# A change to a kernel

A Trainium2 kernel in raw Bass. Each change is traced through the code before it is run; then its result is given, and at the end why.

## The inputs

From the reference program:

~~~python
D_MODEL = 1024
BATCH = 1
SEQ = 512
DEPTH = 2
HEAD_DIM = 64
ROPE_THETA = 10000.0
Q_BLOCK = 128
A_HEADS = 8
A_KV_HEADS = 2
A_WINDOW = 128
B_HEADS = 4
IDX_HEADS = 4
IDX_DIM = 64
IDX_TOPK_MAX = 256
IDX_W_SCALE = (IDX_HEADS * IDX_DIM) ** -0.5
C_HEADS = 4
C_NOPE = 64
C_ROPE = 32
C_V = 64
C_Q_RANK = 256
C_KV_RANK = 128
A_Q = A_HEADS * HEAD_DIM
A_KV = A_KV_HEADS * HEAD_DIM
B_Q = B_HEADS * HEAD_DIM
B_KV = HEAD_DIM
IDX_Q = IDX_HEADS * IDX_DIM
IN_SPLITS = (A_Q, A_KV, A_KV, B_Q, B_KV, B_KV, IDX_Q, IDX_DIM, IDX_HEADS, C_Q_RANK, C_KV_RANK, C_ROPE)
IN_COLS = A_Q + 2 * A_KV + B_Q + 2 * B_KV + IDX_Q + IDX_DIM + IDX_HEADS + C_Q_RANK + C_KV_RANK + C_ROPE
MIX_WIDTH = A_HEADS * HEAD_DIM + B_HEADS * HEAD_DIM + C_HEADS * C_V
N_EXPERTS = 16
N_GROUPS = 4
EXPERTS_PER_GROUP = N_EXPERTS // N_GROUPS
TOP_K = 2
D_EXPERT = 256
DEEPNORM_ALPHA = (2 * DEPTH) ** 0.25
DEEPNORM_BETA = (8 * DEPTH) ** -0.25
LN_EPS = 1e-5
RMS_EPS = 1e-6
N_A_LAYERS = DEPTH // 2
def setup_inputs(seed=0):
    out = dict(first_inputs(seed))
    for name, value in second_inputs(seed + 1).items():
        if name != "x":
            out[name + "_2"] = value
    return out
def setup_inputs(seed=0):
    import zlib
    import numpy as np
    out = dict(_drawn_inputs(seed))
    spreads = {}
    factors = {'attn_sinks': 6.903, 'c_q_norm_g': 8.0, 'c_kv_norm_g': 8.0}
    for name, (base, spread) in spreads.items():
        noise = np.random.default_rng([zlib.crc32(name.encode()), seed]).standard_normal(out[name].shape)
        drawn = base * np.exp(spread * noise) if base else spread * noise
        out[name] = __import__('jax').numpy.asarray(drawn.astype(out[name].dtype))
    for name, factor in factors.items():
        out[name] = (out[name] * factor).astype(out[name].dtype)
    return out
~~~

## The kernel

This version passes the check below. Parts that the changes do not touch are left out, as marked.

~~~python
from contextlib import ExitStack
import numpy as np
import concourse.bass as bass
from concourse import mybir
F32, F32R, I32 = mybir.dt.float32, mybir.dt.float32r, mybir.dt.int32
ALU = mybir.AluOpType
ACT = mybir.ActivationFunctionType
AX = mybir.AxisListType
P, T, D, L = 128, 512, 1024, 2
KD = D // P
NT = T // P
HD = 64
ALPHA = float((2 * L) ** 0.25)
LN_EPS, RMS_EPS = 1e-5, 1e-6
TOPK = 128
E, TOKG = 16, 4
RING = 2
SLOT = 12 * P + 32
GK = 11
MASKED = -1.0e30
CAUSAL = -1.0e38
TAKEN = -3.0e38
J_ROPE, N_ROPE, J_UP, J_OUT, N_JOBS = 6, 11, 17, 18, 18 + 8
A_ROPE, A_UP, A_OUT, A_ROUTER, A_MOE, N_ACC = 6, 17, 25, 33, 34, 42
UNITS = 64
UNITS_D = 64 * 1
NTILES = 7
SLOTS = NTILES * P
STEPS = 4 * NTILES
M_SLOT, M_UNITS = 1024, 6
C_IOTA, C_UPPER, C_ONES, C_COL = 0, SLOTS, SLOTS + P, SLOTS + 2 * P
C_THR, C_BASE, C_STEP, C_TILE = C_COL + NTILES, C_COL + NTILES + 3, C_COL + NTILES + 7, C_COL + NTILES + 11
C_COLS = C_TILE + 3
W_FULL, W_KR, W_VA, W_VB, W_UP, W_DOWN = KD * P, KD * 64, KD * P, KD * 68, 12 * P, GK * P
# ... lines 35 to 41 stand in the diff
def build_program(nc, a, out):
    keys_dram = [nc.dram_tensor(f"keys_scratch_{n}", (P, KD * T), F32R, kind="Internal").ap() for n in ("hi", "lo")]
    with ExitStack() as ctx:
        cursor = [(nc.sbuf_base + 63) // 64 * 64]
        def sb(name, shape, dt=F32):
            size = int(np.prod(shape[1:])) * 4
            t = nc.alloc_sbuf_tensor_at(name, shape, dt, offset=cursor[0])
            cursor[0] += (size + 31) // 32 * 32
            assert cursor[0] <= nc.sbuf_usable_end, name
            return t
        def flat(t):
            return t[:, :, :].rearrange("p k t -> p (k t)")
        def one(ap, i):
            return ap[bass.ds(i, 1)].rearrange("a p n -> (a p) n")
        x = sb("x", [P, KD, T])
        at_xs_hi = cursor[0]
        xs_hi = sb("xs_hi", [P, KD, T], F32R)
        at_xs_lo = cursor[0]
        xs_lo = sb("xs_lo", [P, KD, T], F32R)
        at_stage = cursor[0]
        stage = sb("w_stage", [P, RING, SLOT])
        at_w_hi = cursor[0]
        w_hi = sb("w_hi", [P, RING, SLOT], F32R)
        at_w_lo = cursor[0]
        w_lo = sb("w_lo", [P, RING, SLOT], F32R)
# ... lines 67 to 91 left out
        qc, kc, krope = sb("q_c", [P, 4, T]), sb("k_c", [P, 4, T]), sb("k_rope", [P, T])
# ... lines 93 to 140 left out
        ht_hi, ht_lo = over(at_xs_hi, "h_turned_hi", [P, 2, 256], F32R, 12288), over(at_xs_lo, "h_turned_lo", [P, 2, 256], F32R, 12288)
# ... lines 142 to 160 left out
        ps = ctx.enter_context(nc.psum_tensor("ps", [P, 8, T], F32))
        STAT, RB, MB = 2, 3, 4
        sem = lambda name: ctx.enter_context(nc.semaphore(name))
        const_landed, layer_landed, late_landed = sem("const_landed"), sem("layer_landed"), sem("late_landed")
        mask_landed = sem("mask_landed")
        w_landed = [sem(f"w_landed{s}") for s in range(RING)]
        w_hi_done = sem("w_hi_done")
        w_split = sem("w_split")
        acc_full = sem("acc_full")
        acc_free = [sem(f"acc_free{b}") for b in range(RING)]
# ... lines 171 to 177 left out
        kr_ready, kr_copied = sem("kr_ready"), sem("kr_copied")
# ... lines 179 to 201 left out
        ht_full, ht_hi_done, ht_split = sem("h_turned_full"), sem("h_turned_hi_done"), sem("h_turned_split")
# ... lines 203 to 211 left out
        JL, AL = N_JOBS // 2, N_ACC // 2
        SECOND = ["ffn0", "pool", "ffn1", "ffn2", "dilated", "ffn3"]
        PAIRS = {"f": 30, "p": 12, "d": 22}
        JS = {n: L * JL + sum(PAIRS[m[0]] for m in SECOND[:i]) for i, n in enumerate(SECOND)}
        AS = {n: L * AL + JS[n] - L * JL for n in SECOND}
# ... lines 217 to 225 left out
        def batches():
# ... lines 227 to 234 left out
            for qt in range(NT):
                yield dict(sinks=False, tiles=slice(6, 8), at=qt * P, units=[
                    dict(q=qc[0:96, h, qt * P:qt * P + P], keys=[(kc[0:96, h, 0:qt * P + P], 0)],
# ... lines 238 to 260 left out
        BA, UD = list(batches()), [list(units_d(e)) for e in range(2)]
# ... lines 262 to 268 left out
        def hold(eng, sem_, value):
            eng.wait_ge(sem_, value)
            eng.sem_inc(waited, 1)
        block = ctx.enter_context(nc.Block())
        @block.sync
        def _(sp):
            def load(jp, s, n, src):
                sp.wait_ge(w_split, 2 * jp + s + 1)
                sp.dma_start(stage[:, s, 0:n], src).then_inc(w_landed[s], 16)
            for s in range(2):
# ... lines 279 to 281 left out
                load(0, s, W_FULL, a["w_in"][4 + FIRST[s][1]])
# ... lines 283 to 287 left out
            for l in range(L):
                j = l * JL
# ... lines 290 to 293 left out
                def first_weights(i):
                    kind, n = FIRST[i]
# ... lines 296 to 298 left out
                    load(j + i // 2, i % 2, F_SIZE[kind], src)
# ... lines 300 to 304 left out
                sp.wait_ge(w_split, RING + 2 * (j + JL))
# ... lines 306 to 313 left out
                def gate_up_weights(st, i):
                    if st > 0:
                        sp.wait_ge(gu_lo, l * 4 * STEPS + 4 * (st - 1) + 2 * i + 2)
                    src = a["w_gu"][bass.ds(group_of(st // 4) * 16 + (l * 64 + st % 4 * 4), 4), :, 512 * i:512 * i + 512]
                    sp.dma_start(gu_stage[i][:, :, :], src.rearrange("c p n -> p c n")).then_inc(gu_landed[i], 16)
                def down_weights(st, i):
                    if st > 0:
                        sp.wait_ge((dn_lo, dn_lo_pool)[i], l * STEPS + st)
# ... lines 322 to 329 left out
                for st in range(STEPS):
                    for i in range(2):
                        if st + 2 < STEPS:
                            gate_up_weights(st + 2, i)
                    for i in range(2):
                        if st + 1 < STEPS:
                            down_weights(st + 1, i)
                sp.wait_ge(gu_lo, 4 * STEPS * (l + 1))
                for s in range(2):
                    if s == 1:
                        sp.wait_ge(dn_lo_pool, STEPS * (l + 1))
                    load(j + JL, s, W_FULL, one(a["w_in"], 15 + 4 + FIRST[s][1]) if l == 0 else one(a["next_in"], 2 + s))
            for name in SECOND:
# ... lines 343 to 353 left out
                elif name == "pool":
# ... lines 355 to 373 left out
                        qk(p2, 1)
                    with sp.Fori(0, 4) as i:
                        for s in range(2):
                            load(j + 18 + i, s, 4 * P, one(a["d_out"], 2 * i + s))
            for m in range(0, KD, 2):
                sp.wait_ge(y_final, m + 2)
                sp.dma_start(out[:, m * T:(m + 2) * T], x[:, m:m + 2, :].rearrange("p k t -> p (k t)")).then_inc(out_stored, 16)
            sp.wait_ge(out_stored, 64)
        @block.gpsimd
        def _(pool):
            nc.gpsimd.memset(ones[:, :], 1.0).then_inc(consts_made, 1)
            nc.gpsimd.memset(pick[:, :], 0.0)
            pool.drain()
            for i in range(8):
                nc.gpsimd.memset(pick[:, 9 * i:9 * i + 1], 1.0).then_inc(consts_made, 1)
            def add_up(n0, values=None):
                for m in range(1, KD - 2):
                    hold(pool, sq_ready, n0 + m + 1)
                    if values is not None:
                        nc.gpsimd.tensor_tensor(sum1[:, :], values[:, 0, :] if m == 1 else sum1[:, :], values[:, m, :], ALU.add)
# ... lines 394 to 402 stand in the diff
                                                (C_STEP, -P, 4, T - P, 0), (C_TILE, 1, 3, 1, 0)):
                    nc.gpsimd.iota(dc[:, at:at + n], [[step, n]], base=base, channel_multiplier=rows,
                                   allow_small_or_imprecise_dtypes=True)
                nc.gpsimd.memset(dc[:, C_ONES:C_ONES + P], 1.0)
                pool.drain().then_inc(dc_made, 1)
                for st in range(STEPS):
                    pool.wait_ge(dn_hi, 2 * (l * STEPS + st) + 2)
                    nc.gpsimd.tensor_tensor(m_lo[5][:, :], dn_stage[1][:, :], m_hi[5][:, :].bitcast(F32), ALU.subtract).then_inc(dn_lo_pool, 1)
                add_up(l * 16 + 8, x)
            add_up(SQ["ffn0"])
            hold(pool, place_free, L + 1)
            pool.dma_start(dcol[:, :], a["dcol"]).then_inc(pos_landed, 16)
            pool.dma_start(sum1[:, :].bitcast(I32).rearrange("p (a t) -> p a t", a=1), a["pos"].partition_broadcast(P)).then_inc(pos_landed, 16)
            for name in ("ffn0_out", "pool", "pool_out", "ffn1", "ffn1_out", "ffn2"):
                add_up(SQ[name])
            for i, ms in enumerate(KEY_TILES):
                hold(pool, hk_split, ms[-1] + 1)
                for t, d in ((hs_hi, keys_dram[0]), (hs_lo, keys_dram[1])):
                    pool.dma_start(d[:, ms[0] * T:(ms[-1] + 1) * T], t[:, GK - KD + ms[0]:GK - KD + ms[-1] + 1, :]
                                   .rearrange("p k t -> p (k t)")).then_inc(hk_stored[i], 16)
            for i in range(len(KEY_TILES)):
                hold(pool, hk_stored[i], 32)
            add_up(SQ["ffn2_out"])
            hold(pool, acc_full, 2 * (AS["ffn2"] + 30))
# ... lines 427 to 429 left out
            hold(pool, place_free, L + 3)
# ... lines 431 to 434 left out
        def _(pe):
# ... lines 436 to 439 left out
            def begin(jp, s, ap, b):
                pe.wait_ge(w_split, 2 * jp + s + 1 + RING)
                pe.wait_ge(acc_free[b], ap + 1)
            def job(jp, s, ap, b, hi, lo, K=KD, M=P, waits=None, before=None, order=None):
                begin(jp, s, ap, b)
                for i, k in enumerate(order or range(K)):
# ... lines 446 to 449 left out
                    last = three(ps[0:M, b, :], w_hi[:, s, k * M:k * M + M], w_lo[:, s, k * M:k * M + M],
# ... lines 451 to 556 left out
            def moe(l, c):
                gu0, st0 = l * 4 * STEPS, l * STEPS
# ... lines 559 to 605 left out
                def gate_up(st, u):
                    pe.wait_ge(gu_lo, gu0 + 4 * st + u + 1)
                    tile, b = st // 4, st % 2
                    for k in (2 * u, 2 * u + 1):
                        at, w = slice(k * P, k * P + P), slice((k % 2) * P, (k % 2) * P + P)
                        last = three(ps[:, b, :], xg_hi[:, tile, at], xg_lo[:, tile, at], parts(m_hi[u])[:, :, w], parts(m_lo[u])[:, :, w],
                                     k == 0, k == KD - 1)
                    last.then_inc(gu_used, 1)
                def turn_h(st):
                    pe.wait_ge(h_done, st0 + st + 1)
                    for f in range(2):
                        last = pe.transpose(ps[:, 2 + st % 2, f * P:f * P + P], h_slot[:, st % 2, f * P:f * P + P], ident[:, :])
                    last.then_inc(ht_full, 1)
                def down(st):
                    tile, e = st // 4, st % 4
                    if e == 0 and tile >= 2:
                        pe.wait_ge(ys_split, l * NTILES + tile - 1)
                    pe.wait_ge(ht_split, st0 + st + 1)
                    for i in range(2):
                        pe.wait_ge((dn_lo, dn_lo_pool)[i], st0 + st + 1)
                        for f in range(2):
                            at = slice(f * P, f * P + P)
                            last = three(ps[:, 4 + 2 * (tile % 2) + i, :], ht_hi[:, st % 2, at], ht_lo[:, st % 2, at],
                                         parts(m_hi[4 + i])[:, :, at], parts(m_lo[4 + i])[:, :, at],
                                         e == 0 and f == 0, e == 3 and f == 1)
                        last.then_inc(dn_used, 1)
                pe.wait_ge(xg_by_act, 2 * (l * KD + KD))
                pe.wait_ge(xg_by_dve, 2 * (l * KD + KD))
# ... lines 634 to 644 stand in the diff
                def back(m, tiles):
                    for i in tiles:
                        if i == NTILES - 1:
                            pe.wait_ge(ys_split, (l + 1) * NTILES)
                        for half in (xg_hi, xg_lo):
                            last = pe.matmul(ps[:, m % 2, :], half[:, i, m * P:m * P + P], selt[:, i, :],
                                             start=i == 0 and half is xg_hi, stop=i == NTILES - 1 and half is xg_lo)
                    if NTILES - 1 in tiles:
                        last.then_inc(acc_full, 1)
                pe.wait_ge(selt_ready, (l + 1) * NTILES)
                pe.wait_ge(ys_split, (l + 1) * NTILES - 1)
                for m in range(KD):
                    pe.wait_ge(acc_free[m % 2], c + 17 + m // 2 + 1)
                    if m < 2:
                        back(m, range(NTILES - 1))
                    else:
                        back(m, range(NTILES))
                    if m == 1:
                        back(0, [NTILES - 1])
                        back(1, [NTILES - 1])
                norm_sums(l * 16 + 8, x)
            pe.wait_ge(consts_made, 9)
            for l in range(L):
                j, c = l * JL, l * AL
# ... lines 669 to 678 left out
                for i in range(17):
                    job(j + i // 2, i % 2, c + i // 2, i % 2, xs_hi, xs_lo, M={"kr": 64, "vb": 68}.get(FIRST[i][0], P),
# ... lines 681 to 693 left out
                pe.wait_ge(w_split, 2 * (j + 8) + 2 + RING)
                for i in range(4):
                    pe.wait_ge(acc_free[(i + 1) % 2], c + 8 + (i + 1) // 2 + 1)
                    for k in range(2):
# ... lines 698 to 700 left out
                        last = three(ps[:, (i + 1) % 2, :], w_hi[:, 1, m:m + P], w_lo[:, 1, m:m + P],
# ... lines 702 to 704 left out
                for i in range(2):
                    pe.wait_ge(acc_free[(i + 1) % 2], c + 10 + (i + 1) // 2 + 1)
                    m = 8 * P + i * P
                    three(ps[:, (i + 1) % 2, :], w_hi[:, 1, m:m + P], w_lo[:, 1, m:m + P],
                          cs_hi[:, 2, :], cs_lo[:, 2, :], True, True).then_inc(acc_full, 1)
                for i in range(2):
                    pe.wait_ge(acc_free[(i + 1) % 2], c + 11 + (i + 1) // 2 + 1)
                    for t in (2 * i, 2 * i + 1):
                        last = three(ps[:, (i + 1) % 2, 256 * (t % 2):256 * (t % 2) + 256],
                                     cs_hi[:, 2, t * P:t * P + P], cs_lo[:, 2, t * P:t * P + P],
                                     w_hi[:, 1, 10 * P:12 * P], w_lo[:, 1, 10 * P:12 * P], True, True)
# ... lines 716 to 720 left out
                pe.wait_ge(kr_copied, l * 4 + 4)
                attend(l)
                def mixed(k):
                    if k == 0:
                        pe.wait_ge(ot_split, l * BATCHES + 8)
                    if k == 4:
                        hold(pe, ot_split, l * BATCHES + BATCHES)
# ... lines 728 to 738 left out
                hold(pe, logits_copied, l + 1)
# ... lines 740 to 776 left out
            def dilated():
                j, c = JS["dilated"], AS["dilated"]
                def two_pairs(p2):
                    n_rope, n_unit, n_v = L * N_ROPE + p2 * 12, L * UNITS + p2 * 16, p2 * 6
                    for e in range(2):
                        jp, cp = j + p2 * 9 + 6 * e, c + p2 * 9 + 6 * e
                        if p2 + e > 0:
                            pe.wait_ge(o_split, p2 * 16 + 8 * e)
                        for i in range(6):
                            if p2 + e + i == 0:
                                first_jobs("dilated", j, c)
                            elif p2 + e > 0 or i > 1:
# ... lines 789 to 791 left out
                                job(jp + i // 2, i % 2, cp + i // 2, i % 2, hi, lo)
                        for i in range(7 if e == 0 else 0):
                            if i < 6:
                                job(jp + 3 + i // 2, i % 2, cp + 3 + i // 2, i % 2, ks_hi, ks_lo)
# ... lines 796 to 815 left out
        def _(act):
            copy = lambda o, i: nc.scalar.activation(o, i, ACT.Copy)
            def split(jp, s, n, free_at=None):
                act.wait_ge(w_landed[s], 16 * jp + 16)
                if free_at is not None:
                    act.wait_ge(acc_full, free_at)
                copy(w_hi[:, s, 0:n], stage[:, s, 0:n]).then_inc(w_hi_done, 1)
# ... lines 823 to 843 left out
            def rotate(c2, b, full):
                act.wait_ge(acc_full, c2 + 1)
                for h in range(4):
                    last = copy(rot[32 * h:32 * h + 32, b, :], ps[32 * (h ^ 1):32 * (h ^ 1) + 32, b, :])
                last.then_inc(rot_ready, 1)
            def attend(l):
# ... lines 850 to 864 left out
                for n in range(N + 6):
                    if n + 2 < N:
                        exps(n + 2)
                    if n < N:
# ... lines 869 to 872 left out
                        copy(probt[:, n % 2, 0:W], ps[:, 4 + n % 2, 0:W]).then_inc(pt_copied, 1)
                    if n - 5 in LAST:
                        B = LAST.index(n - 5)
# ... lines 876 to 878 left out
                        copy(xs_hi[:, ba["tiles"], ba["at"]:ba["at"] + P],
                             ps[:, 0, 0:nt * P].rearrange("p (a n) -> p a n", n=P)).then_inc(ot_hi_done, 1)
            def attend_wide(U, c0, hi_of):
# ... lines 882 to 888 left out
                for n in range(N + 1):
# ... lines 890 to 892 left out
                    if m >= 0:
                        act.wait_ge(o_full, c0 + m + 1)
                        copy(hi_of(U[m]), ps[U[m]["row"]:U[m]["row"] + 64, m % 2, 0:P]).then_inc(o_hi_done, 1)
                    if n < N:
# ... lines 897 to 900 left out
                        copy(dprobt[:, 0:W], ps[:, 6:8, :].rearrange("p b t -> p (b t)")[:, 0:W]).then_inc(pt_copied, 1)
            def silu_pair(jp, ap, n, s0, s1):
                split(jp + 1, 0, s0, 2 * ap + 1)
                act.wait_ge(gate_scaled, n + 1)
                nc.scalar.activation(sg[:, :], tmp[:, 0, :], ACT.Silu).then_inc(sg_ready, 1)
                split(jp + 1, 1, s1, 2 * ap + 2)
            def down_squares(n0, j1, c1, n_w, n_next, Y=y):
                with act.Fori(0, 3) as i:
                    for s in range(2):
                        split(j1 + i, s, n_w, 2 * (c1 + i) + s + 1)
                        act.wait_ge(acc_free[s], c1 + 2 + i)
                        square(n0 + 2 * i + s, s, Y[:, bass.ds(2 * i + s, 1), :])
                if n_next is not None:
                    split(j1 + 3, 0, n_next, 2 * (c1 + 3) + 1)
# ... lines 915 to 917 left out
                if n_next is not None:
                    split(j1 + 3, 1, n_next, 2 * (c1 + 3) + 2)
            def moe(l):
                gu0, st0 = l * 4 * STEPS, l * STEPS
                def hi(st, u):
                    act.wait_ge(gu_landed[u // 2] if u < 4 else dn_landed[u - 4], 16 * (st0 + st + 1))
                    if st > 0 and u < 4:
                        act.wait_ge(gu_used, gu0 + 4 * (st - 1) + u + 1)
                    if st > 0 and u >= 4:
                        act.wait_ge(dn_used, 2 * (st0 + st - 1) + u - 3)
                    copy(parts(m_hi[u]), staged(u)).then_inc(gu_hi if u < 4 else dn_hi, 1)
# ... lines 929 to 932 left out
                for t in range(NT):
                    act.wait_ge(xt_full, l * NT + t + 1)
                    b = 4 + 2 * (t % 2)
                    copy(xt_hi[:, t, :], ps[:, b:b + 2, :].rearrange("p b t -> p (b t)")).then_inc(xt_hi_done, 1)
                for u in range(3):
                    hi(0, u)
                act.wait_ge(gates_ready, l + 1)
                copy(g_hi[:, :], rt[:, 0, :]).then_inc(g_hi_done, 1)
                by_tile = lambda ap: ap.rearrange("p (a n) -> p a n", n=P)
                for k in range(KD):
                    b, at = 4 * (k % 2), slice(k * P, k * P + P)
                    act.wait_ge(xg_full, 4 * (l * KD + k) + 1)
                    copy(xg_hi[:, 0:NT, at], by_tile(ps[:, b, :])).then_inc(xg_by_act, 1)
                    act.wait_ge(xg_full, 4 * (l * KD + k) + 4)
                    copy(xg_lo[:, NT:NTILES, at], by_tile(ps[:, b + 3, 0:SLOTS - T])).then_inc(xg_by_act, 1)
                hi(0, 3)
                act.wait_ge(gt_full, l + 1)
                copy(gt2[:, 0:T], ps[0:E, 0, :])
                copy(gt2[:, T:SLOTS], ps[0:E, 1, 0:SLOTS - T]).then_inc(gt_copied, 1)
                act.wait_ge(row_full, l + 1)
                copy(slot_row[:, :], ps[:, 3, :]).then_inc(row_copied, 1)
                hi(0, 4)
                hi(0, 5)
                for u in range(4):
# ... lines 957 to 967 stand in the diff
                    if st + 1 < STEPS:
                        silu(st + 1)
                        hi(st + 1, 4)
                        hi(st + 1, 5)
                    if st % 4 == 3:
                        tile = st // 4
                        b = 4 + 2 * (tile % 2)
                        act.wait_ge(dn_used, 2 * (st0 + st) + 2)
                        copy(xg_hi[:, tile, :], ps[:, b:b + 2, :].rearrange("p b t -> p (b t)")).then_inc(ys_hi_done, 1)
            for m in range(KD):
                if m % 4 == 0:
                    act.wait_ge(x_landed[m // 4], 16)
                copy(xs_hi[:, m, :], x[:, m, :]).then_inc(xs_hi_done, 1)
                if m % 4 == 3:
                    split(0, m // 4, W_FULL)
            act.wait_ge(const_landed, 144)
            copy(wr_hi[:, :], wr[:, :]).then_inc(wr_hi_done, 1)
            for l in range(L):
                j, c = l * JL, l * AL
# ... lines 987 to 994 left out
                for i in range(17):
                    kind, n = FIRST[i]
                    if i + 2 < 18:
                        split(j + (i + 2) // 2, i % 2, F_SIZE[FIRST[i + 2][0]], 2 * c + i + 1)
                    else:
                        split(j + 9, 0, W_FULL, 2 * c + 17)
                    if kind == "head":
                        rotate(2 * c + i, i % 2, True)
                    elif kind == "c":
                        act.wait_ge(acc_full, 2 * c + i + 1)
                        copy(cfeat[:, n, :], ps[:, i % 2, :]).then_inc(c_copied, 1)
                        act.drain().then_inc(acc_free[i % 2], 1)
                    elif kind in ("va", "vb"):
                        N = P if kind == "va" else 68
                        act.wait_ge(acc_full, 2 * c + i + 1)
                        copy(rot[0:N, i % 2, :], ps[0:N, i % 2, :]).then_inc(v_evacuated, 1)
                        act.drain().then_inc(acc_free[i % 2], 1)
                    for at, m, N, o, bank in ((4, 0, 68, vb, 6), (9, 1, P, va, 5)):
                        if i == at:
                            act.wait_ge(v_turned, 2 * l + m + 1)
                            copy(flat(o), ps[:, bank, 0:NT * N]).then_inc(act_copied, 1)
# ... lines 1016 to 1018 left out
                    if i == 13:
                        for n in range(3):
                            act.wait_ge(c_tile, 3 * l + n + 1)
                            copy(cs_hi[:, n, :], cfeat[:, n, :]).then_inc(c_hi_done, 1)
                for i in range(4):
                    act.wait_ge(acc_full, 2 * c + 18 + i)
                    copy(qc[0:64, i, :], ps[0:64, (i + 1) % 2, :]).then_inc(act_copied, 1)
                for i in range(2):
                    act.wait_ge(acc_full, 2 * c + 22 + i)
                    copy(kc[0:64, 2 * i, :], ps[0:64, (i + 1) % 2, :]).then_inc(act_copied, 1)
                    copy(kc[0:64, 2 * i + 1, :], ps[64:128, (i + 1) % 2, :]).then_inc(act_copied, 1)
                    act.drain().then_inc(acc_free[(i + 1) % 2], 1)
                for i in range(2):
                    act.wait_ge(acc_full, 2 * c + 24 + i)
                    copy(vc[:, 2 * i:2 * i + 2, :].rearrange("p a b -> p (a b)"), ps[:, (i + 1) % 2, :]).then_inc(act_copied, 1)
                    act.drain().then_inc(acc_free[(i + 1) % 2], 1)
                split(j + 9, 1, W_FULL, 2 * c + 25)
                attend(l)
                for m in range(KD):
                    if m < 6:
                        split(j + 10 + m // 2, m % 2, W_FULL, 2 * (c + 12) + m + 2)
# ... lines 1040 to 1043 left out
                copy(gates_t[:, :], ps[0:E, 1, :]).then_inc(logits_copied, 1)
# ... lines 1045 to 1048 left out
                for m in range(KD):
                    if m in (2, 4):
                        split(j + JL, m // 2 - 1, W_FULL)
# ... lines 1052 to 1054 left out
            def dense(name, last=False):
# ... lines 1056 to 1058 left out
                for g in range(2):
                    jg, c_g, n_g = j + 15 * g, c + 15 * g, 22 * n + GK * g
                    i0 = 0
                    if name == "ffn2" and g == 0:
                        i0 = len(KEY_TILES)
                        for i in range(i0):
                            silu_pair(jg + i, c_g + i, n_g + i, W_FULL, W_FULL)
                            for m in KEY_TILES[i]:
                                act.wait_ge(hk_ready, m + 1)
                                copy(by_class(hs_hi[:, GK - KD + m, :], True), by_class(y[:, m, :])).then_inc(hk_hi_done, 1)
# ... lines 1069 to 1071 left out
                    if g == 0:
                        with act.Fori(0, 3) as i:
                            for s in range(2):
                                split(jg + 12 + i, s, W_DOWN, 2 * (c_g + 11 + i) + s + 1)
                        for s in range(2):
                            split(jg + 15, s, W_FULL, 2 * (c_g + 14) + s + 1)
# ... lines 1078 to 1086 left out
            for m in range(8):
                n_w = W_FULL if m < 6 else 2 * P
                split(j + 1 + m // 2, m % 2, n_w, 2 * c + m + 1)
                act.wait_ge(c_tile, 3 * L + m + 1)
                copy(po_hi[:, m, :], tmp[:, m % 2, :]).then_inc(k_hi_done, 1)
            for m in range(8):
                n_w = 2 * P if m < 6 else W_FULL
                split(j + 5 + m // 2, m % 2, n_w, 2 * c + 8 + m + 1)
                act.wait_ge(tile_ready, 8 * (1 + 2 * L) + m + 1)
                copy(xs_hi[:, m, :], tmp[:, m % 2, :]).then_inc(xs_hi_done, 1)
# ... lines 1097 to 1102 left out
            with act.Fori(0, 2) as p2:
                for e in range(2):
                    jp, cp = j + p2 * 9 + 6 * e, c + p2 * 9 + 6 * e
                    for i in range(6):
                        split(jp + 1 + i // 2, i % 2, W_FULL, 2 * cp + i + 1)
                        rotate(2 * cp + i, i % 2, True)
                    for i in range(7 if e == 0 else 0):
                        if i < 6:
                            act.wait_ge(acc_full, 2 * cp + 7 + i)
                            copy(rot[:, i % 2, :], ps[:, i % 2, :]).then_inc(v_evacuated, 1)
                            act.drain().then_inc(acc_free[i % 2], 1)
                            split(jp + 4 + i // 2, i % 2, W_FULL, 2 * cp + 7 + i)
                        if i >= 1:
                            act.wait_ge(v_turned, 2 * L + p2 * 6 + i)
                            copy(dv[:, :, P * (i - 1):P * i],
# ... lines 1118 to 1123 left out
        def _(v):
            V = nc.vector
            tt, ts, stt = V.tensor_tensor, V.tensor_scalar, V.scalar_tensor_tensor
            def split(jp, s, n):
                v.wait_ge(w_hi_done, 2 * jp + s + 1)
                tt(w_lo[:, s, 0:n], stage[:, s, 0:n], w_hi[:, s, 0:n].bitcast(F32), ALU.subtract).then_inc(w_split, 1)
            def norm_columns(n, kind, n0, half=False):
# ... lines 1131 to 1136 left out
                if kind == "ln":
# ... lines 1138 to 1141 left out
                    stt(var[:, 0:4], ps[:, STAT, 0:4], 1.0 / D, t[:, 0:4], ALU.mult, ALU.subtract)
                    v.drain()
                    ts(var[:, 0:4], var[:, 0:4], LN_EPS, None, ALU.add)
                elif kind == "rms":
# ... lines 1146 to 1167 left out
            def norm(n, kind, n0, half=False, meanwhile=None):
# ... lines 1169 to 1171 left out
                hold(v, rb_full, n + 1)
            def layer_norm(n, f, src, n0, meanwhile=None):
                norm(n, "ln", n0, meanwhile=meanwhile)
                for i in range(KD + 3):
# ... lines 1176 to 1179 left out
                    if i >= 3:
                        m = i - 3
                        v.wait_ge(xs_hi_done, 8 * f + m + 1)
                        tt(xs_lo[:, m, :], x[:, m, :], xs_hi[:, m, :].bitcast(F32), ALU.subtract).then_inc(xs_ready, 1)
# ... lines 1184 to 1191 left out
            def top_round(work):
                v.drain()
                V.max(max8[:, :], work)
                v.drain()
                V.match_replace(work, max8[:, :], work, TAKEN)
            def attend(l, rounds):
                c0, N = l * UNITS, len(UN)
                def mask_scores(n):
# ... lines 1200 to 1203 left out
                    hold(v, s_full, c0 + n + 1)
# ... lines 1205 to 1207 left out
                    if un["last"] and BA[un["B"]]["sinks"]:
                        s_ = un["B"] % 2
                        v.drain()
                        tt(sink_e[:, s_, :], nmax[:, s_, :], nsink[:, :], ALU.subtract).then_inc(sink_in, 1)
                def normalise(B):
                    ba, s_ = BA[B], B % 2
                    nh = len(ba["units"])
                    v.wait_ge(p_exp, c0 + LAST[B] + 1)
                    total = sums_a[:, s_, 0:nh]
                    if ba["sinks"]:
                        v.wait_ge(sink_done, l * NT + B + 1)
                        tt(total, total, sink_e[:, s_, :], ALU.add)
                        v.drain()
                    V.reciprocal(rinv[:, s_, 0:nh], total)
# ... lines 1222 to 1225 left out
                    r = rinv[:, s_, 0:nh]
                    if ba["sinks"]:
                        o, src = (ap.rearrange("p (t h d) -> p t h d", t=4, h=2) for ap in (rows_o[:, s_, :], ps[:, 6 + s_, :]))
                        r = r.rearrange("p (h t) -> p t h", h=2).unsqueeze(3).to_broadcast([P, 4, 2, 64])
                    else:
                        o, src = (ap[:, 0:256].rearrange("p (h d) -> p h d", h=4) for ap in (rows_o[:, s_, :], ps[:, 6 + s_, :]))
                        r = r.unsqueeze(2).to_broadcast([P, 4, 64])
                    tt(o, src, r, ALU.mult).then_inc(rows_ready, 1)
                def low(B):
                    ba = BA[B]
                    nt = ba["tiles"].stop - ba["tiles"].start
                    at = (ba["tiles"], slice(ba["at"], ba["at"] + P))
                    v.wait_ge(ot_hi_done, l * BATCHES + B + 1)
                    tt(xs_lo[:, at[0], at[1]], ps[:, 0, 0:nt * P].rearrange("p (a n) -> p a n", n=P),
                       xs_hi[:, at[0], at[1]].bitcast(F32), ALU.subtract).then_inc(ot_split, 1)
                for n in range(2):
                    mask_scores(n)
                for n in range(N + 8):
                    if n + 2 < N:
# ... lines 1245 to 1253 stand in the diff
                            ts(work, work, TAKEN * 0.99, MASKED, ALU.is_gt, ALU.mult)
                        v.drain()
                    if n - 7 in LAST:
                        low(LAST.index(n - 7))
            def attend_wide(U, c0, hi_of, lo_of):
                N, d0 = len(U), c0 - L * UNITS
                def mask_scores(n):
                    b, W, bank = n % D_RING, U[n]["W"], D_BANKS[n % 2]
                    if n >= D_RING:
                        v.wait_ge(pt_full, c0 + n - D_RING + 1)
                    hold(v, s_full, c0 + n + 1)
                    src = ps[:, bank:bank + 2, :].rearrange("p b t -> p (b t)")[:, 0:W]
                    V.tensor_tensor_reduce(dprob[:, b, 0:W], src, mask_d[:, U[n]["mask"], :], -U[n]["scale"], 3.0e38, ALU.add, ALU.min,
                                           col[:, b, 0:1]).then_inc(masked, 1)
                mask_scores(0)
                for n in range(N + 1):
                    if n < N:
                        b, W = n % D_RING, U[n]["W"]
                        v.wait_ge(p_exp, c0 + n + 1)
# ... lines 1273 to 1278 left out
                    if m >= 0:
                        v.wait_ge(o_hi_done, d0 + m + 1)
                        tt(lo_of(U[m]), ps[U[m]["row"]:U[m]["row"] + 64, m % 2, 0:P], hi_of(U[m]).bitcast(F32),
                           ALU.subtract).then_inc(o_split, 1)
# ... lines 1283 to 1289 left out
            def out_tiles(j1, c1, n_w, more, Y, add, tile=None):
                tile = tile or out_tile
                with v.Fori(0, 3) as i:
                    for s in range(2):
                        split(j1 + i, s, n_w)
                        tile(c1 + i, s, 2 * i + s, Y, add)
                if more:
                    split(j1 + 3, 0, W_FULL)
# ... lines 1298 to 1349 left out
            def row_low(l, t):
                b = 4 + 2 * (t % 2)
                v.wait_ge(xt_hi_done, l * NT + t + 1)
                tt(xt_lo[:, t, :], ps[:, b:b + 2, :].rearrange("p b t -> p (b t)"), xt_hi[:, t, :].bitcast(F32),
                   ALU.subtract).then_inc(xt_split, 1)
# ... lines 1355 to 1393 left out
            def experts(l):
                gu0, st0 = l * 4 * STEPS, l * STEPS
                gate = rt[:, 4, 0:4 * NTILES]
                def lo(st, u):
                    if u < 4:
                        v.wait_ge(gu_hi, gu0 + 4 * st + u + 1)
                    else:
                        v.wait_ge(dn_hi, 2 * (st0 + st) + 1)
                    tt(parts(m_lo[u]), staged(u), parts(m_hi[u]).bitcast(F32), ALU.subtract)\
                        .then_inc(gu_lo if u < 4 else dn_lo, 1)
                def hidden_slot(st):
                    v.wait_ge(silu_done, st0 + st + 1)
                    by_f = lambda t: t[:, st % 2, :].rearrange("p (f n) -> p f n", f=2)
                    stt(by_f(h_slot), by_f(sg_slot), gate[:, st:st + 1], gate_or_up(st, 1), ALU.mult, ALU.mult).then_inc(h_done, 1)
                v.wait_ge(g_hi_done, l + 1)
                tt(g_lo[:, :], rt[:, 0, :], g_hi[:, :].bitcast(F32), ALU.subtract).then_inc(g_split, 1)
                for u in range(3):
                    lo(0, u)
                by_tile = lambda ap: ap.rearrange("p (a n) -> p a n", n=P)
                for k in range(KD):
                    b, at = 4 * (k % 2), slice(k * P, k * P + P)
                    v.wait_ge(xg_full, 4 * (l * KD + k) + 2)
                    ts(xg_lo[:, 0:NT, at], by_tile(ps[:, b + 1, :]), 1.0, None, ALU.mult).then_inc(xg_by_dve, 1)
                    v.wait_ge(xg_full, 4 * (l * KD + k) + 3)
                    ts(xg_hi[:, NT:NTILES, at], by_tile(ps[:, b + 2, 0:SLOTS - T]), 1.0, None, ALU.mult).then_inc(xg_by_dve, 1)
                lo(0, 3)
                v.wait_ge(gs_full, l + 1)
                V.tensor_reduce(gate.rearrange("p (a j) -> p a j", j=4),
                                ps[:, 2, 0:NTILES * E].rearrange("p (a g j) -> p a j g", g=4, j=4), AX.X, ALU.add)
                v.drain()
                lo(0, 4)
                for u in range(4):
# ... lines 1426 to 1437 stand in the diff
                    if st + 1 < STEPS:
                        hidden_slot(st + 1)
                        lo(st + 1, 4)
                    if 1 <= st <= NTILES:
                        if st == 1:
                            v.wait_ge(row_copied, l + 1)
                        ts(selt[:, st - 1, :], slot_row[:, :], dc[:, C_COL + st - 1:C_COL + st], None, ALU.is_equal).then_inc(selt_ready, 1)
                    if st % 4 == 3:
                        tile = st // 4
                        b = 4 + 2 * (tile % 2)
                        v.wait_ge(ys_hi_done, l * NTILES + tile + 1)
                        tt(xg_lo[:, tile, :], ps[:, b:b + 2, :].rearrange("p b t -> p (b t)"), xg_hi[:, tile, :].bitcast(F32),
                           ALU.subtract).then_inc(ys_split, 1)
            def scale_gate(ap):
                v.wait_ge(acc_full, 2 * ap + 1)
                tt(tmp[:, 0, :], ps[:, 0, :], rstd[:, :], ALU.mult).then_inc(acc_free[0], 1)
                v.drain().then_inc(gate_scaled, 1)
            def hidden(ap, n, k):
                v.drain()
                v.wait_ge(acc_full, 2 * ap + 2)
# ... lines 1458 to 1465 left out
                tt(hs_lo[:, bass.ds(k, 1), :], h3, hs_hi[:, bass.ds(k, 1), :].bitcast(F32), ALU.subtract).then_inc(h_ready, 1)
            v.sem_inc(w_split, RING)
            for b in range(RING):
# ... lines 1469 to 1472 left out
            for m in range(KD):
                v.wait_ge(xs_hi_done, m + 1)
                tt(xs_lo[:, m, :], x[:, m, :], xs_hi[:, m, :].bitcast(F32), ALU.subtract).then_inc(xs_ready, 1)
                if m % 4 == 3:
                    split(0, m // 4, W_FULL)
            v.wait_ge(const_landed, 144)
            v.wait_ge(wr_hi_done, 1)
            tt(wr_lo[:, :], wr[:, :], wr_hi[:, :].bitcast(F32), ALU.subtract).then_inc(wr_ready, 1)
            for l in range(L):
                j, c = l * JL, l * AL
                v.wait_ge(layer_landed, l * 48 + 48)
                ts(nsink[:, :], nsink[:, :], -1.0, None, ALU.mult)
                cos, sin = tabs[:, 0:1, :], tabs[:, 1:2, :]
                def index_sum(n):
                    qt, h = IX[n]
                    work, src, wcol = maskb[:, qt, 0:(qt + 1) * P], rl[:, n % 2, 0:(qt + 1) * P], vb[:, qt, 64 + h:65 + h]
                    if n == 0:
                        v.wait_ge(act_copied, l * COPIES + 1)
                        V.tensor_copy(maskb[:, 0, 0:P], mask_c[:, 3 * P:T])
                    v.drain()
                    v.wait_ge(ix_relu, l * len(IX) + n + 1)
                    if h == 0:
                        ts(work, src, wcol, None, ALU.mult).then_inc(ix_used, 1)
                    else:
                        stt(work, src, wcol, work, ALU.mult, ALU.add).then_inc(ix_used, 1)
                    if h == 3:
                        v.drain()
                        stt(work, mask_c[:, (3 - qt) * P:T], CAUSAL / MASKED, work, ALU.mult, ALU.add)
                rounds = [maskb[:, qt, 0:(qt + 1) * P] for qt in range(1, NT) for i in range(TOPK // 8)]
# ... lines 1502 to 1510 stand in the diff
                        n_rope += 1
                    elif kind == "c":
                        v.wait_ge(c_copied, 3 * l + n + 1)
                        tt((sum2[:, :], sq[:, 0, :], sum1[:, :])[n], cfeat[:, n, :], cfeat[:, n, :], ALU.mult)
                        if n == 1:
                            v.drain()
                            tt(sum2[:, :], sum2[:, :], sq[:, 0, :], ALU.add)
                        if n == 2:
                            v.drain().then_inc(stat_in, 1)
                    elif kind == "kr":
                        v.wait_ge(acc_full, 2 * c + i + 1)
                        tt(krope[64:96, :], ps[0:32, 1, :], tabc[0:32, :], ALU.mult)
                        tt(tmp[64:96, 1, :], ps[32:64, 1, :], tabc[32:64, :], ALU.mult).then_inc(acc_free[1], 1)
                        v.drain()
                        tt(krope[64:96, :], krope[64:96, :], tmp[64:96, 1, :], ALU.add).then_inc(kr_ready, 1)
                    for n in range(12):
                        if 5 + n // 2 == i:
                            index_sum(n)
                    if i == 11:
# ... lines 1530 to 1535 left out
                    if i == 14:
                        for n in range(3):
                            v.wait_ge(c_hi_done, 3 * l + n + 1)
                            tt(cs_lo[:, n, :], cfeat[:, n, :], cs_hi[:, n, :].bitcast(F32), ALU.subtract).then_inc(c_ready, 1)
                    for _ in range(ROUNDS_EARLY.get(i, 0)):
                        top_round(rounds[early])
# ... lines 1542 to 1550 left out
                split(j + 9, 1, W_FULL)
                attend(l, rounds[early:])
                for m in range(KD):
                    if m < 6:
                        split(j + 10 + m // 2, m % 2, W_FULL)
# ... lines 1556 to 1564 left out
                for m in range(KD):
                    if m in (2, 4):
                        split(j + JL, m // 2 - 1, W_FULL)
# ... lines 1568 to 1571 left out
            def low_part(name, m):
# ... lines 1573 to 1576 left out
                stt(lo, t, ngain[:, GAIN[name], m:m + 1], hi, ALU.mult, ALU.subtract).then_inc(xs_ready, 1)
# ... lines 1578 to 1593 left out
            def dense(name, after, last=False):
                j, c, n = JS[name], AS[name], int(name[3])
                for g in range(2):
                    jg, c_g = j + 15 * g, c + 15 * g
                    n_g = 22 * n + GK * g
                    def hidden_tile(i):
                        split(jg + 1 + i, 0, W_FULL)
                        scale_gate(c_g + i)
                        split(jg + 1 + i, 1, W_FULL)
                        hidden(c_g + i, n_g + i, i)
                    def gate_up(i0, i1):
                        with v.Fori(i0, i1) as i:
                            hidden_tile(i)
                    if name == "ffn2" and g == 0:
# ... lines 1608 to 1610 left out
                        for i, ms in enumerate(KEY_TILES):
                            v.wait_ge(hk_stored[i], 32)
                            gate_up(GK - KD + ms[0], min(GK - KD + ms[-1] + 1, GK - 1))
                    else:
                        gate_up(0, GK - 1)
                    if name == "ffn0" and g == 0:
                        angles()
                    split(jg + GK, 0, W_DOWN)
                    scale_gate(c_g + GK - 1)
                    split(jg + GK, 1, W_DOWN)
# ... lines 1621 to 1627 left out
                    if g == 0:
                        split(jg + 15, 1, W_FULL)
# ... lines 1630 to 1633 left out
                residual(name + "_out", y, True, None if last else lambda: split(j + 30, 1, W_FULL), after)
# ... lines 1635 to 1641 left out
            def reduce_angles(i):
# ... lines 1643 to 1647 left out
                ts(turns, turns, 12582912.0, None, ALU.subtract)
# ... lines 1649 to 1658 left out
            def keys_input(ms):
                for m in ms:
                    stt(y[:, m, :], x[:, m, :], ngain[:, GAIN["keys"], m:m + 1], rstd[:, :], ALU.mult, ALU.mult).then_inc(hk_ready, 1)
                for m in ms:
                    v.wait_ge(hk_hi_done, m + 1)
                    k = GK - KD + m
                    tt(by_class(hs_lo[:, k, :], True), by_class(y[:, m, :]), by_class(hs_hi[:, k, :], True).bitcast(F32),
                       ALU.subtract).then_inc(hk_split, 1)
# ... lines 1667 to 1675 left out
            for m in range(KD):
                g = m // 2
                split(j + 1 + m // 2, m % 2, W_FULL if m < 6 else 2 * P)
# ... lines 1679 to 1691 left out
                stt(t, src[:, 16:16 + T], 1.0 / (2 << g), u0[:, 16:16 + T], ALU.mult, ALU.subtract)
# ... lines 1693 to 1695 left out
                tt(t[:, 0:16], t[:, 0:16], u0[:, 16:32], ALU.subtract).then_inc(c_tile, 1)
                v.wait_ge(k_hi_done, m + 1)
                v.drain()
                tt(po_lo[:, m, :], t, po_hi[:, m, :].bitcast(F32), ALU.subtract).then_inc(k_ready, 1)
            for m in range(KD):
                split(j + 5 + m // 2, m % 2, 2 * P if m < 6 else W_FULL)
# ... lines 1702 to 1706 left out
                tt(xs_lo[:, m, :], tmp[:, m % 2, :], xs_hi[:, m, :].bitcast(F32), ALU.subtract).then_inc(xs_ready, 1)
            out_tiles(j + 9, c + 8, W_FULL, True, y, False)
            residual("pool_out", y, False, lambda: split(j + 12, 1, W_FULL), "ffn1")
# ... lines 1710 to 1718 left out
            with v.Fori(0, 2) as p2:
                for e in range(2):
                    jp, cp = j + p2 * 9 + 6 * e, c + p2 * 9 + 6 * e
                    for i in range(6):
                        split(jp + 1 + i // 2, i % 2, W_FULL)
                        rope(2 * cp + i, L * N_ROPE + p2 * 12 + 6 * e + i, i % 2, dq[:, i:i + 1, :],
                             *(q_tab if i < 3 else (cos, sin)))
                    for i in range(6 if e == 0 else 0):
                        split(jp + 4 + i // 2, i % 2, W_FULL)
# ... lines 1728 to 1736 left out
            residual("dilated_out", yd, False, lambda: split(j + 22, 1, W_FULL), "ffn3")
# ... lines 1738 to 1840 left out
~~~

## The check

Each version is built for the chip and then run in the instruction-level simulator with its race detector on. The run must end, and the outputs must be finite and agree with the reference within bounds. A version can fail by a data race, a semaphore race, a deadlock, NaN or inf, wrong values, a read of memory that it has not written, or a refusal by the build. The simulator fills memory that was never written with NaN and refuses most reads of bytes that still belong to an earlier tile.

## Change 1, to the kernel above

~~~diff
--- before.py
+++ after.py
@@ -35,7 +35,7 @@
 FIRST = [("head", 8), ("head", 9), ("head", 10), ("vb", 0), ("c", 0), ("c", 1), ("c", 2), ("kr", 0), ("va", 0), ("head", 4),
          ("head", 0), ("head", 1), ("head", 2), ("head", 3), ("head", 5), ("head", 6), ("head", 7), ("up", 0)]
 F_SIZE = {"head": W_FULL, "c": W_FULL, "va": W_FULL, "vb": W_VB, "kr": W_KR, "up": W_UP}
-ROUNDS_EARLY = {6: 2, 7: 2, 8: 3, 9: 2, 10: 2, 11: 2, 12: 2, 13: 2, 14: 2, 15: 2, 16: 2}
+ROUNDS_EARLY = {6: 2, 7: 3, 8: 3, 9: 2, 10: 2, 11: 2, 12: 3, 13: 2, 14: 2, 15: 3, 16: 2}
 BATCHES = 12
 TWO_PI = (6.28125, 0.0019350051879882812, 3.019916050561733e-07)
 PI_BELOW = 3.1415925
@@ -394,9 +394,16 @@
                     nc.gpsimd.tensor_tensor(sum2[:, :], sq[:, 0, :] if m == 1 else sum2[:, :], sq[:, m % 2, :], ALU.add)
                     pool.drain().then_inc(sq_used, 2 if m == 1 else 1)
             for l in range(L):
-                hold(pool, kr_ready, l + 1)
-                for h in range(4):
-                    nc.gpsimd.tensor_copy(kc[64:96, h, :], krope[64:96, :]).then_inc(kr_copied, 1)
+                pool.wait_ge(w_split, RING + 2 * l * JL + 2)
+                for i in range(2, 18):
+                    jp, s_, n = l * JL + i // 2, i % 2, F_SIZE[FIRST[i][0]]
+                    pool.wait_ge(w_hi_done, 2 * jp + s_ + 1)
+                    nc.gpsimd.tensor_tensor(w_lo[:, s_, 0:n], stage[:, s_, 0:n], w_hi[:, s_, 0:n].bitcast(F32), ALU.subtract)\
+                        .then_inc(w_split, 1)
+                    if i == 11:
+                        hold(pool, kr_ready, l + 1)
+                    if i in (11, 12, 13, 14):
+                        nc.gpsimd.tensor_copy(kc[64:96, i - 11, :], krope[64:96, :]).then_inc(kr_copied, 1)
                 add_up(l * 16, x)
                 hold(pool, w_split, RING + 2 * (l + 1) * JL)
                 for at, step, n, base, rows in ((C_IOTA, 1, SLOTS, 0, 0), (C_COL, P, NTILES, 0, 1), (C_THR, P, 3, P, 0), (C_BASE, P, 4, 0, 0),
@@ -634,11 +641,10 @@
                 for u in range(4):
                     gate_up(0, u)
                 for st in range(STEPS):
-                    for u in range(2):
-                        if st + 1 < STEPS:
-                            gate_up(st + 1, u)
+                    if st + 1 < STEPS:
+                        gate_up(st + 1, 0)
                     turn_h(st)
-                    for u in (2, 3):
+                    for u in (1, 2, 3):
                         if st + 1 < STEPS:
                             gate_up(st + 1, u)
                     down(st)
@@ -957,11 +963,11 @@
                     hi(1, u)
                 silu(0)
                 for st in range(STEPS):
+                    act.wait_ge(ht_full, st0 + st + 1)
+                    copy(ht_hi[:, st % 2, :], ps[:, 2 + st % 2, 0:256]).then_inc(ht_hi_done, 1)
                     if st + 2 < STEPS:
                         hi(st + 2, 0)
                         hi(st + 2, 1)
-                    act.wait_ge(ht_full, st0 + st + 1)
-                    copy(ht_hi[:, st % 2, :], ps[:, 2 + st % 2, 0:256]).then_inc(ht_hi_done, 1)
                     if st + 2 < STEPS:
                         hi(st + 2, 2)
                         hi(st + 2, 3)
@@ -1245,9 +1251,9 @@
                         mask_scores(n + 2)
                     if n - 3 in LAST:
                         normalise(LAST.index(n - 3))
-                    if n < len(rounds):
-                        top_round(rounds[n])
-                    elif n == len(rounds):
+                    if n % 2 == 0 and n // 2 < len(rounds):
+                        top_round(rounds[n // 2])
+                    elif n == 2 * len(rounds):
                         v.drain()
                         for qt in range(1, NT):
                             work = maskb[:, qt, 0:(qt + 1) * P]
@@ -1426,12 +1432,12 @@
                     lo(1, u)
                 hidden_slot(0)
                 for st in range(STEPS):
+                    v.wait_ge(ht_hi_done, st0 + st + 1)
+                    tt(ht_lo[:, st % 2, :], ps[:, 2 + st % 2, 0:256], ht_hi[:, st % 2, :].bitcast(F32), ALU.subtract)\
+                        .then_inc(ht_split, 1)
                     if st + 2 < STEPS:
                         lo(st + 2, 0)
                         lo(st + 2, 1)
-                    v.wait_ge(ht_hi_done, st0 + st + 1)
-                    tt(ht_lo[:, st % 2, :], ps[:, 2 + st % 2, 0:256], ht_hi[:, st % 2, :].bitcast(F32), ALU.subtract)\
-                        .then_inc(ht_split, 1)
                     if st + 2 < STEPS:
                         lo(st + 2, 2)
                         lo(st + 2, 3)
@@ -1502,9 +1508,8 @@
                 early, n_rope = 0, 0
                 for i in range(17):
                     kind, n = FIRST[i]
-                    if i + 2 < 18:
-                        split(j + (i + 2) // 2, i % 2, F_SIZE[FIRST[i + 2][0]])
-                    else:
+                    if i == 16:
+                        v.wait_ge(w_split, RING + 2 * (j + 9))
                         split(j + 9, 0, W_FULL)
                     if kind == "head":
                         rope(2 * c + i, l * N_ROPE + n_rope, i % 2, heads[:, n:n + 1, :], cos, sin)
~~~

### Trace

1. The hunks, in order.
- H1: `ROUNDS_EARLY` entries 7, 12, 15 go from 2 to 3; touches `early`, `rounds`, `maskb`, `max8`.
- H2: GpSimd takes over the `w_lo` splits for jobs i = 2..17 (`stage`, `w_hi`, `w_lo`, `w_hi_done`, `w_split`); the four `kc` copies move into that loop (`kr_ready`, `kr_copied`).
- H3: PE `moe`: `turn_h(st)` comes after `gate_up(st + 1, 0)` only; banks 0–3.
- H4: ACT: the `ht_hi` copy moves ahead of `hi(st + 2, 0/1)`.
- H5: DVE `attend`: late rounds on even n only; the mask is finalised at `n == 2 * len(rounds)`.
- H6: DVE: the `ht_lo` subtraction moves ahead of `lo(st + 2, 0/1)`.
- H7: DVE drops splits 2..17 and waits on `w_split` before `split(j + 9, 0, W_FULL)`.

2. H2 and H7, the `w_split` count. JL = 26 // 2 = 13, so a layer has 26 jobs; DVE seeds the semaphore with RING = 2. For l = 0, DVE's two opening splits give 4, and GpSimd's `wait_ge(w_split, RING + 2 * l * JL + 2)` asks for 4. For l = 1 it asks for 2 + 26 + 2 = 30, reached by DVE's `split(j + JL, 0)` and `split(j + JL, 1)`. GpSimd's 16 increments take l = 0 from 4 to 20. DVE's new wait is 2 + 2·9 = 20 (46 for l = 1), then job 18 gives 21. Can increments of two engines mix? GpSimd's first follows a wait on DVE's last, and DVE's next follows a wait on GpSimd's last. Both hand-overs are closed by the two new `wait_ge` lines.

3. H2, one split. For job i, 2·jp + s_ + 1 = 26l + i + 1, the same `w_hi_done` value the removed DVE `split` used (i = 2: 3; i = 17: 18). ACT increments it after `w_landed` and after `acc_full ≥ 2c + i − 1`, when PE has finished job i − 2 in that slot. So the read of `stage` and the overwrite of `w_lo[:, s_]` are ordered through ACT. PE's `begin` waits for 26l + i + 3, which is job i's own increment. SP's `load` of job i + 2 waits for the same value before it overwrites `stage`. All three operands are SBUF on 128 partitions, so GpSimd's ban on PSUM is not touched. n is at most W_UP = 1536, inside SLOT = 1568. Sharing the port with DVE blocks but does not corrupt.

4. Does each split complete before the next increments? Split i + 1 needs `w_hi_done` for job i + 1, which needs the load of i + 1, which needs split i − 1 complete. Adjacent splits i and i + 1 can both be in flight. The Trainium skill, "GPSIMD Engine Reference", states that each core starts the next instruction once it finishes its own share and that completion needs all eight cores. Every core therefore finishes split i before split i + 1, so i + 1 cannot be complete earlier. The splits write different slots, and each core reads only its own partitions.

5. What did the removed DVE splits also order? Each carried `wait_ge(w_hi_done, ...)`, which implied `acc_full ≥ 2c + i + 1` at trip i, the finish of job i. The `c` branch waits `c_copied`, `kr` waits `acc_full, 2 * c + i + 1`, `index_sum` waits `ix_relu`. `rope` takes `2 * c + i` as an argument; its body is left out. The wait also placed ACT's earlier work before DVE's trip; `index_sum` has its own `act_copied` wait for `vb`. No printed DVE access depended on the removed wait.

6. H2, `kc` copies. `kr` is FIRST[7]; DVE raises `kr_ready` at trip 7, needing jobs 0..7 only, which need splits up to 7. GpSimd holds for it after split 11, so there is no cycle. Heads 0..3 are written at i = 11..14, four increments, matching PE's `kr_copied ≥ l * 4 + 4`. ACT writes `kc[0:64]`, disjoint from 64:96. Overwrite of `krope` in layer 1 happens long after PE's wait. `kc` of layer 0 was last read before `add_up`, which precedes the next trip on GpSimd. Aliases of `kc` are declared in lines left out; the copies only come later than before.

7. H1, round counts. `rounds` has 3 × 16 = 48 entries. The old early total is 23 (ten 2s and a 3), the new one 26, leaving 22 late instead of 25. Entries 0–15 are qt = 1, 16–31 qt = 2, 32–47 qt = 3. Is a round ever run on a tile before its scores are complete? Cumulative rounds per trip: i = 6: 2, 7: 5, 8: 8, 9: 10, 10: 12, 11: 14, 12: 17, 13: 19, 14: 21, 15: 24, 16: 26. `index_sum(n)` runs at i = 5 + n // 2: n = 0..3 finish at i = 6, 4..7 at i = 8, 8..11 at i = 10. The rounds sit after `index_sum` within a trip. qt = 2 first appears at index 16, trip 12, past trip 10. `IX` is left out; with four heads per tile, all twelve sums end by trip 10. The early rounds stay on finished tiles.

8. H5, when the mask is finalised. Before: n = 25. After: n = 44, with rounds at n = 0, 2, ..., 42. n = 44 is even but 22 < 22 fails, so the `elif` fires; the loop runs to N + 8 = 72 with UNITS = 64. All 48 rounds still run. The question is whether a unit reads `maskb` before n = 44. `mask_scores(n + 2)` comes ahead of the finalisation in each trip, so units up to 46 are masked before it; the first unit with a final mask is 47 (28 before).

9. Which units use `maskb`? BATCHES = 12 with A 8 heads × 4 tiles = 32 units, B 16, C 16, total 64 if every head is one unit. The printed `yield` with `tiles=slice(6, 8)` uses `qc`, `kc`, and sits at line 236; lines 227–234 come before it and lines 238–260 after. Eight lines before fit the sink batches, 32 units; C then takes units 32–47, and B, which needs the indexer mask, units 48–63. PE's `mixed` waits `ot_split` 8 at k = 0 and 12 at k = 4, which leaves tiles 4, 5 waiting for the last batches; that agrees with B last, though it does not prove it. On that order unit 48 is masked at n = 46, two trips after the `ts` and its `v.drain()`. The order of the B batches is not printed.

10. H3, H4, H6: a cycle? Trip st on PE: `gate_up(st+1, 0)` needs `lo(st+1, 0)` from DVE trip st − 1. `turn_h(st)` needs `hidden_slot(st)`, also trip st − 1. ACT's `ht_hi` copy needs only `turn_h(st)`. `hi(st+2, 1)` needs `gu_used` of `gate_up(st+1, 1)`, which needs `lo(st+1, 1)` from trip st − 1. For st = 0, `lo(1, u)` precedes the loop; for st = 27 only `turn_h` and `down` remain. Every wait points backwards.

11. Reuse of bank 2 + st % 2 and `ht_*`. `turn_h(st)` follows PE's wait `ht_split ≥ st0 + st` in `down(st − 1)`, so the reads of trip st − 2 are over. ACT overwrites `ht_hi[:, st % 2]` after `ht_full`, raised by a transpose behind `down(st − 2)`; the Trainium skill, "PSUM — Partial Sum Buffer", says matmuls complete in program order. DVE reads the bank after `ht_hi_done`, apart from ACT. `gate_up(st+1, 0)` keeps its place on bank (st+1) % 2, and increment order on each semaphore is unchanged.

12. Weighing. Counts, hand-overs and bank use close. The riskiest new access is GpSimd's write of `w_lo`, closed by `pool.wait_ge(w_hi_done, ...)` and DVE's `wait_ge(w_split, RING + 2 * (j + 9))`. The remaining doubt is the finalisation at n = 44, which would give wrong values if a B unit lay below 47; the printed lines point to B at 48. The version should pass.

Verdict before the run: it passes the check (chance of passing: 77 in 100).

### Result

The version failed with a data race.

~~~text
RaceCondition: Serialization hazard (Pool instruction with Q7 core 4 reading SBUF partitions 64-79 then Pool instruction with Q7 core 0 reading SBUF partitions 64-79): the earlier instruction is Pool instruction #25 and engine Pool is only synchronized with Pool instructions through #23 when the current instruction issues; two Q7 cores both reading, or both writing, the same 16 SBUF partitions at the same time can corrupt data and hang the Pool engine (seen on trn2 hardware). Make the Pool engine wait for the earlier instruction's completion before it issues the current one.
Earlier instruction:
I-2116 :  PL TensorTensor wait:S[w_hi_done]>=12 out=[dt.float32r@w_lo_54_set+1568:[[3136, 128], [1, 1024]]] in=[dt.float32@w_stage_52_set+1568:[[3136, 128], [1, 1024]], dt.float32@w_hi_53_set+1568:[[3136, 128], [1, 1024]]] op=AluOpType.subtract  update:S[w_split]++1
Current instruction:
I-2119 :  PL TensorCopy out=[dt.float32@k_c_84_set+131072:[[2048, 32], [1, 512]]] in=[dt.float32@k_rope_85_set+32768:[[512, 32], [1, 512]]]  update:S[kr_copied]++1
~~~

## Trying a fix

The message pairs Pool instruction #25, I-2116, the split of i = 11 (`w_hi_done` >= 12), with I-2119, the first `kc` copy. Q7 cores are counted from the operand's start partition: the split starts at 0, so core 4 reads partitions 64-79; the copy starts at 64, so core 0 reads them. `w_hi_done` and `kr_ready` do not cover split 11's completion; Pool is synchronized only through #23. Moving the copies between splits set this off. Splits 12 to 14 meet their copies alike, and each copy meets the next split with the cores reversed. Each copy therefore needs a wait on both sides. Split i brings `w_split` to `RING + 2 * l * JL + i + 1`; its copy brings `kr_copied` to `l * 4 + i - 10`. Waiting beside each copy keeps the change's interleaving.

~~~diff
--- before.py
+++ after.py
@@ -404,5 +404,7 @@
                         hold(pool, kr_ready, l + 1)
                     if i in (11, 12, 13, 14):
+                        pool.wait_ge(w_split, RING + 2 * l * JL + i + 1)
                         nc.gpsimd.tensor_copy(kc[64:96, i - 11, :], krope[64:96, :]).then_inc(kr_copied, 1)
+                        pool.wait_ge(kr_copied, l * 4 + i - 10)
                 add_up(l * 16, x)
                 hold(pool, w_split, RING + 2 * (l + 1) * JL)
~~~

Both transitions between the core layouts now follow completion. For l = 0 the waits are `w_split` 12 to 15 and `kr_copied` 1 to 4; for l = 1 they are 38 to 41 and 5 to 8. Every counted increment is already issued by Pool, so no wait closes a cycle. DVE increments `w_split` again only after 20 or 46. The remaining risk is a fault the stop hid, chiefly the mask finalised at n = 44 or a dependence in a left-out line. Chance of passing: 77 in 100.

The patched version passed the check.

The pass bears out that completion waits on both sides of each copy remove the fault; the patched version was not run on a chip. It cures the fault and keeps the copies spread among the splits, giving up only Pool's overlap around them. Neither half of the wait pair was run alone. "Every counted increment is already issued by Pool" is false of `w_split`: DVE's earlier increments count too, and Pool has already waited for them. The `w_split` values given with the patch are also wrong: `RING + 2 * l * JL + i + 1` with `RING = 2` gives 14 to 17 for l = 0 and 40 to 43 for l = 1. The code of the patch is right; only the figures left out `RING`.

## Why change 1 failed

The message gives the rule: two Q7 cores must not both read, or both write, the same 16 partitions at once, whatever the tensors. The Trainium skill, "GPSIMD Engine Reference", warns that consecutive Pool instructions are no barrier. Before the change, `kr_ready` came through PE's `consts_made` wait, later Pool work ended in the drain of `add_up`, and PE's `kr_copied` wait likely ordered the copies before the next `add_up`.

The trace in hindsight. Step 6 went wrong by omission. It checked the moved copies for a cycle, for their count and for "ACT writes `kc[0:64]`, disjoint from 64:96", but never looked at their new neighbours on GpSimd. Step 3 ordered the splits against ACT, PE and SP; among GpSimd's own instructions, step 4 ordered split against split only.

Step 4 cited the warning about Pool instructions, then closed with "each core reads only its own partitions". That holds between two 128-partition splits. It was never tested against a 32-partition copy starting at 64.

The printed loop showed the gap: a `[:, s_, 0:n]` split followed by a `[64:96]` copy at i = 11..14, with no drain and no wait on `w_split`, while `add_up` and the `iota` block end in `pool.drain()`. Step 12 named `w_lo` as riskiest instead. The counts of steps 2, 7 and 8 recount correctly; the patched version leaves the n = 44 finalisation untouched and passes the check.

To carry over. When a change interleaves GpSimd instructions that start at different partitions, so that different Q7 cores both read, or both write, the same 16 partitions, such as a 128-partition op next to a `[64:96]` copy, check for a drain or a wait on the earlier one's completion on both sides, even if they share no tensor.
